# A change to a kernel

A Trainium2 kernel in Tile. Each change is traced through the code before it is run; then its result is given, and at the end why.

## The inputs

From the reference program:

~~~python
D_MODEL = 2048
BATCH = 1
SEQ = 256
DEPTH = 1
CHUNK = 64
GDN_HEAD_DIM = 128
GDN_WIDTH = D_MODEL // 2
GDN_HEADS = GDN_WIDTH // GDN_HEAD_DIM
SC_WIDTH = D_MODEL - GDN_WIDTH
GDN_CONV = 4
SC_CONV = 3
FFN_CONV = 3
N_MEM = 256
XATTN_HEADS = 4
XATTN_HEAD_DIM = D_MODEL // XATTN_HEADS
D_FF = ((8 * D_MODEL // 3 + 255) // 256) * 256
N_MIX_IN = 4 * GDN_WIDTH + 2 * GDN_HEADS + 3 * SC_WIDTH
EPS = 1e-6
Q_BLOCK = 128
HEAD_WIDTH = 128
MLA_HEADS = (D_MODEL // 2) // HEAD_WIDTH
MLA_NOPE_DIM = 128
MLA_ROPE_DIM = 64
MLA_V_DIM = 128
MLA_QK_DIM = MLA_NOPE_DIM + MLA_ROPE_DIM
MLA_Q_RANK = 768
MLA_KV_RANK = 512
MLA_WIDTH = MLA_HEADS * MLA_V_DIM
FOX_HEADS = (D_MODEL // 2) // HEAD_WIDTH
FOX_HEAD_DIM = HEAD_WIDTH
FOX_WIDTH = FOX_HEADS * FOX_HEAD_DIM
D_MIX = MLA_WIDTH + FOX_WIDTH
ROPE_THETA = 10000.0
NORM_EPS = 1e-6
IN_SPLITS = (MLA_Q_RANK, MLA_KV_RANK, MLA_ROPE_DIM, MLA_WIDTH,
             FOX_WIDTH, FOX_WIDTH, FOX_WIDTH, FOX_HEADS, FOX_WIDTH)
def setup_inputs(seed=0):
    out = dict(first_inputs(seed))
    for name, value in second_inputs(seed + 1).items():
        if name != "x":
            out[name + "_2"] = value
    return out
def setup_inputs(seed=0):
    import zlib
    import numpy as np
    out = dict(_drawn_inputs(seed))
    spreads = {}
    factors = {'gdn_out_norm': 7.736,
     'xattn_norm': 8.0,
     'mem_norm': 8.0,
     'ffn_norm': 4.529,
     'g_q_latent_2': 8.0,
     'g_kv_latent_2': 6.037,
     'g_post_2': 30.931,
     'b_forget_2': 64.0}
    for name, (base, spread) in spreads.items():
        noise = np.random.default_rng([zlib.crc32(name.encode()), seed]).standard_normal(out[name].shape)
        drawn = base * np.exp(spread * noise) if base else spread * noise
        out[name] = __import__('jax').numpy.asarray(drawn.astype(out[name].dtype))
    for name, factor in factors.items():
        out[name] = (out[name] * factor).astype(out[name].dtype)
    return out
~~~

## The kernel

This version passes the check below. Parts that the changes do not touch are left out, as marked.

~~~python
import math
from contextlib import ExitStack
import numpy as np
import concourse.bass as bass
import concourse.tile as tile
from concourse import mybir
F32 = mybir.dt.float32
F32R = mybir.dt.float32r
I32 = mybir.dt.int32
AF = mybir.ActivationFunctionType
ALU = mybir.AluOpType
AX = mybir.AxisListType
PSUM = bass.MemoryType.PSUM
MUL, ADD, SUB, MAXI, MINI = ALU.mult, ALU.add, ALU.subtract, ALU.max, ALU.min
P = 128
TOK = 256
D = 2048
KD = D // P
EPS = 1e-6
DFF = 5632
NFF = DFF // P
BIG = 1.0e30
_C = {}
_n = 0
for _name, _w in (
    ("mix", 16), ("xat", 16), ("memn", 16), ("ffn", 16), ("fin", 16), ("pre", 16),
    ("gconv", 96), ("sconv", 24), ("fconv", 264), ("gout", 1), ("gq", 6), ("gkv", 4),
    ("alog", 8), ("dtb", 8), ("bf", 8), ("invf", 1), ("sign", 1), ("hpi", 1),
):
    _C[_name] = (_n, _w)
    _n += _w
NCOL = _n
LEVELS = (16, 32, 64)
NMAT = 4 + len(LEVELS) + 2
MEM_AT = 100
WARM = 5
SECTIONS = ((0, 16), (16, 32), (32, 44))
class Ev:
    def __init__(self):
        self.ok = False
class XT(Ev):
    def __init__(self, b=None):
        super().__init__()
        if b is not None:
            self.make(b)
    def make(self, b):
        self.t = b.S("x", dt=F32R)
        self.hi = self.t[:, 0:TOK]
        self.lo = self.t[:, TOK : 2 * TOK]
class Job(list):
    def __init__(self):
        super().__init__()
        self.st = {"joined": False}
    def join(self):
        self.st["joined"] = len(self) == 2
        return self
class Half:
    def __init__(self, b, n):
        self.b, self.sl, self.ok = b, {}, [False] * n
    def __getitem__(self, i):
        if i // 2 not in self.sl:
            self.sl[i // 2] = self.b.S("hf")
        return self.sl[i // 2][:, (i % 2) * TOK : (i % 2 + 1) * TOK]
    def slab(self, j):
        self[2 * j]
        return self.sl[j]
def fl(ap):
    return ap.bitcast(F32)
def r3(ap, n):
    return ap.rearrange("p (a b) -> p a b", a=n)
def bc(col, n):
    return col.unsqueeze(2).to_broadcast([P, col.shape[1], n])
def bcm(mat, n):
    return mat.unsqueeze(1).to_broadcast([P, n, mat.shape[1]])
def block_rows(d):
    return bass.AP(tensor=d.tensor, offset=0, ap=[[P, P], [P * P + P, 4], [1, P]])
def block_diag(d):
    return bass.AP(tensor=d.tensor, offset=0, ap=[[16 * P + 16, 32], [P, 16], [1, 16]])
class Builder:
    LOOK_HI = 3
    LOOK_LO = 2
    NRAW = 8
    def __init__(self, ctx, tc, A):
        self.tc, self.nc, self.A = tc, tc.nc, A
        nc = self.nc
        self.V, self.AC, self.G, self.T = nc.vector, nc.scalar, nc.gpsimd, nc.tensor
        self.cp = ctx.enter_context(tc.tile_pool(name="cp", bufs=1))
        self.wp = ctx.enter_context(tc.tile_pool(name="wp", bufs=1))
        self.sp = ctx.enter_context(tc.tile_pool(name="sp", bufs=1))
        self.mp = ctx.enter_context(tc.tile_pool(name="mp", bufs=4, space=PSUM))
        self.dp = ctx.enter_context(tc.tile_pool(name="dp", bufs=1, space=bass.MemoryType.DRAM))
        self.qp = ctx.enter_context(tc.tile_pool(name="qp", bufs=4, space=PSUM))
        self.n = 0
        self.gens, self.fresh, self.posts = [], [], []
        self.psfree, self.mmlive = 4, 0
    def _t(self, pool, w, tag, bufs, nm, dt):
        self.n += 1
        return pool.tile([P, w], dt, tag=tag, bufs=bufs, name=f"{nm}{self.n}")
    def S(self, nm, dt=F32):
        return self._t(self.sp, 512, "s", 55, nm, dt)
    def H(self, nm):
        return self._t(self.sp, TOK, "h", 18, nm, F32)
    def Cc(self, nm):
        return self._t(self.sp, 16, "c", 40, nm, F32)
    def ps(self):
        assert self.psfree > 0
        self.psfree -= 1
        return self._t(self.qp, 512, "q", 4, "ps", F32)
    def psdone(self, n=1):
        self.psfree += n
    def pre(self):
        while not self.pres:
            yield
        return self.pres.pop(0)
    def col(self, name, i=0, n=1):
        o = _C[name][0] + i
        return self.cst[:, o : o + n]
    def add(self, gen):
        self.fresh.append(gen)
    def step(self):
        for g in list(self.gens):
            try:
                next(g)
            except StopIteration:
                self.gens.remove(g)
        self.gens += self.fresh
        self.fresh = []
    def need(self, ev):
        n = 0
        while not ev.ok:
            self.run_posts()
            self.step()
            n += 1
            assert n < 300, "work that never gets ready"
    def run_posts(self):
        while self.posts and all(e.ok for e in self.posts[0][0]):
            _, g = self.posts.pop(0)
            try:
                next(g)
                self.fresh.append(g)
            except StopIteration:
                pass
    def unit(self, src, F, mm, post=None):
        return (src, F, mm, post)
    def mmbank(self):
        n = 0
        while self.mmlive >= 4:
            self.run_posts()
            if self.mmlive >= 4:
                self.step()
            n += 1
            assert n < 300, "no bank gets free"
        self.mmlive += 1
        return self._t(self.mp, 512, "m", 4, "mm", F32)
    def rel(self):
        self.mmlive -= 1
    def highs(self, ps, hi, j0, xs, k0, n, first):
        for j in range(n):
            x = xs[k0 + j]
            self.need(x)
            self.T.matmul(ps, hi[:, (j0 + j) * P : (j0 + j + 1) * P], x.t, start=first and j == 0, stop=False)
    def lows(self, ps, lo, j0, xs, k0, n):
        for j in range(n):
            self.T.matmul(ps[:, 0:TOK], lo[:, (j0 + j) * P : (j0 + j + 1) * P], xs[k0 + j].hi,
                          start=False, stop=False)
    def blocks(self, ps, hi, lo, j0, xs, k0, n, first, last, held=()):
        m = n - 1 if last else n
        self.highs(ps, hi, j0, xs, k0, m, first)
        if last:
            self.need(xs[k0 + m])
        for h in held:
            self.lows(ps, *h)
        self.lows(ps, lo, j0, xs, k0, n)
        if last:
            self.T.matmul(ps, hi[:, (j0 + m) * P : (j0 + m + 1) * P], xs[k0 + m].t, start=first and m == 0, stop=True)
    def merge(self, ps, out):
        t = self.H("mg")
        self.AC.copy(t, ps[:, TOK:])
        yield
        self.V.tensor_tensor(out, ps[:, 0:TOK], t, ADD)
        self.rel()
    def times(self, ps, out, R):
        t = self.H("ms")
        yield from self.merge(ps, t)
        while not R.ok:
            yield
        dst = out
        if not isinstance(out, bass.AP):
            dst = yield from out
        self.V.tensor_tensor(dst, t, R.b, MUL)
        return dst
    def scaled_pre(self, ps, R):
        pre = []
        def get():
            pre.append((yield from self.pre()))
            return pre[0][:, 4:]
        yield from self.times(ps, get(), R)
        return pre[0]
    def jobB(self, w, ui, parts, xs, post, srcs=None):
        units, k0 = Job(), 0
        st = units.st
        K = sum(parts)
        for i, nk in enumerate(parts):
            def mm(hi, lo, k0=k0, nk=nk):
                if k0 == 0:
                    st["ps"] = self.mmbank()
                    if st["joined"]:
                        self.highs(st["ps"], hi, 0, xs, 0, nk, True)
                        st["held"] = [(lo, 0, xs, 0, nk)]
                        return
                self.blocks(st["ps"], hi, lo, 0, xs, k0, nk, k0 == 0, k0 + nk == K, st.pop("held", ()))
            last = i == len(parts) - 1
            pf = (lambda: [((), post(st["ps"]))]) if last else None
            src = self.A[w][ui + i] if srcs is None else srcs[i]
            units.append(self.unit(src, nk * P, mm, pf))
            k0 += nk
        return units
    def jobB_pair(self, w, ui, nk, xs, posts):
        st = {}
        def mm(hi, lo):
            for n in range(2):
                st[n] = self.mmbank()
                self.blocks(st[n], hi, lo, n * nk, xs, 0, nk, True, True)
        pf = lambda: [((), posts[n](st[n])) for n in range(2)]
        return [self.unit(self.A[w][ui], 2 * nk * P, mm, pf)]
    def jobA(self, w, ui, K, xs, post, ready=(), early=None):
        st, units, held = {}, [], []
        n = K // 2
        def half(hi, lo, i, t):
            for j in range(2):
                k = 2 * i + j
                x = xs[k]
                self.need(x)
                c, s, ps = slice(j * 512, (j + 1) * 512), slice(t * P, (t + 1) * P), st["ps"][t]
                self.T.matmul(ps, x.hi[:, s], hi[:, c], start=k == 0, stop=False)
                self.T.matmul(ps, x.hi[:, s], lo[:, c], start=False, stop=False)
                self.T.matmul(ps, x.lo[:, s], hi[:, c], start=False, stop=k == K - 1)
        for i in range(n):
            def mm(hi, lo, i=i):
                if i == 0:
                    st["ps"] = [self.mmbank(), self.mmbank()]
                half(hi, lo, i, 0)
                held.append((hi, lo, i))
                if early and n - 1 > i >= n - self.LOOK_LO - 2:
                    return
                if early and i == n - 1:
                    for _ in early(st["ps"][0]):
                        pass
                while held:
                    half(*held.pop(0), 1)
            last = i == n - 1
            pf = (lambda: [(ready, post(st["ps"]))]) if last else None
            units.append(self.unit(self.A[w][ui + i], 1024, mm, pf))
        return units
    @staticmethod
    def skew(jobs, m):
        out = []
        for i in range(max(len(j) for j in jobs[:m])):
            for j in jobs[:m]:
                if i < len(j):
                    out.append(j[i])
        for j in jobs[m:]:
            out += j.join()
        return out
    def load(self, i):
        if i < len(self.units):
            src, F = self.units[i][:2]
            r = self._t(self.wp, 1024, "raw", self.NRAW, "raw", F32)
            self.nc.sync.dma_start(r[:, 0:F], src[:, 0:F])
            self.raw[i] = r
    def split_hi(self, i):
        if i < len(self.units):
            F = self.units[i][1]
            hi = self._t(self.wp, 1024, "whi", self.LOOK_HI + 1, "whi", F32R)
            self.AC.copy(hi[:, 0:F], self.raw[i][:, 0:F])
            self.whi[i] = hi
    def split_lo(self, i):
        if i < len(self.units):
            F = self.units[i][1]
            lo = self._t(self.wp, 1024, "wlo", self.LOOK_LO + 2, "wlo", F32R)
            self.V.tensor_tensor(lo[:, 0:F], self.raw.pop(i)[:, 0:F], fl(self.whi[i][:, 0:F]), SUB)
            self.wlo[i] = lo
            self.load(i + self.NRAW)
    def stream(self, units, hooks):
        for i in range(len(self.whi), self.LOOK_HI):
            self.split_hi(i)
        for i in range(len(self.wlo), self.LOOK_LO):
            self.split_lo(i)
        for i, u in enumerate(units):
            self.split_hi(i + self.LOOK_HI)
            self.split_lo(i + self.LOOK_LO)
            for h in hooks.get(id(u), ()):
                h()
            u[2](self.whi.pop(i), self.wlo.pop(i))
            if u[3] is not None:
                self.posts += u[3]()
            self.run_posts()
            self.step()
        while self.posts or self.gens or self.fresh:
            self.run_posts()
            self.step()
    def split(self, src, x, s=slice(0, TOK)):
        self.AC.copy(x.hi[:, s], src)
        self.V.tensor_tensor(x.lo[:, s], src, fl(x.hi[:, s]), SUB)
    def rsq(self, v, w):
        y, q = self.Cc("ry")[:, 0:w], self.Cc("rq")[:, 0:w]
        self.AC.activation(y, v, AF.Sqrt)
        yield
        self.V.reciprocal(y, y)
        self.V.tensor_tensor(q, y, y, MUL)
        self.V.scalar_tensor_tensor(q, q, -0.5, v, MUL, MUL)
        self.V.scalar_tensor_tensor(y, q, 1.5, y, ADD, MUL)
        return y
    def split_tile(self, src):
        hi, lo = self.S("th", dt=F32R), self.S("tl", dt=F32R)
        self.AC.copy(hi, src)
        self.V.tensor_tensor(lo, src, fl(hi), SUB)
        return hi, lo
    def mm3(self, ps, a, b, first, last):
        self.T.matmul(ps, a[0], b[0], start=first, stop=False)
        self.T.matmul(ps, a[0], b[1], start=False, stop=False)
        self.T.matmul(ps, a[1], b[0], start=False, stop=last)
    def sums(self, accs):
        yield
        while self.psfree < 1:
            yield
        ps = self.ps()
        for i, a in enumerate(accs):
            a = a if isinstance(a, list) else [a]
            for t in range(2):
                for j, b in enumerate(a):
                    self.T.matmul(ps[:, 2 * i + t : 2 * i + t + 1], b[:, t * P : (t + 1) * P],
                                  self.ones[:, 0:1], start=j == 0, stop=j == len(a) - 1)
        return ps
    def spread(self, cols, n):
        w = self.S("dg")
        for i in range(n):
            self.V.tensor_scalar(w[:, i * P : (i + 1) * P], self.ones, cols[:, i : i + 1], None, MUL)
        yield
        yield
        while self.psfree < 1:
            yield
        ps = self.ps()
        for i in range(n):
            self.T.transpose(ps[:, i * P : (i + 1) * P], w[:, i * P : (i + 1) * P], self.ident)
        return ps
    def g_rms(self, R, acc, width):
        ps = yield from self.sums([acc])
        yield
        v = self.Cc("v")[:, 0:2]
        self.V.tensor_scalar(v, ps[:, 0:2], 1.0 / width, EPS, MUL, ADD)
        self.psdone()
        R.c = yield from self.rsq(v, 2)
        ps = yield from self.spread(R.c, 2)
        yield
        R.b = self.H("rb")
        self.AC.copy(R.b, ps[:, 0:TOK])
        self.psdone()
        R.ok = True
    def prep(self, src, gain, x, acc, first):
        self.AC.activation(x.hi, src, AF.Identity, scale=gain)
        if first:
            self.AC.activation(acc, src, AF.Square)
        else:
            sq = self.H("sq")
            self.AC.activation(sq, src, AF.Square)
            self.G.tensor_tensor(acc, acc, sq, ADD)
        yield
        self.V.scalar_tensor_tensor(x.lo, src, gain, fl(x.hi), MUL, SUB)
        x.ok = True
    def conv(self, pre, taps, K):
        t = self.H("cv")
        o = 4 - (K - 1)
        yield
        self.AC.activation(t, pre[:, o : o + TOK], AF.Identity, scale=taps[:, 0:1])
        yield
        for j in range(1, K):
            self.V.scalar_tensor_tensor(t, pre[:, o + j : o + j + TOK], taps[:, j : j + 1], t, MUL, ADD)
        self.pres.append(pre)
        return t
    def constants(self):
        nc, A = self.nc, self.A
        self.cst = self.cp.tile([P, NCOL], F32, name="cst")
        self.mats = self.cp.tile([P, NMAT * P], F32, name="mats")
        self.neg = self.cp.tile([P, 3 * P], F32, name="neg")
        self.mixg = self.cp.tile([P, KD], F32, name="mixg")
        nc.scalar.dma_start(self.mixg, A["cst"][:, 0:KD])
        m = lambda i: self.mats[:, i * P : (i + 1) * P]
        self.ident, self.ones, self.upper, self.causal = m(0), m(1), m(2), m(3)
        self.lev = [m(4 + i) for i in range(len(LEVELS))]
        self.eye16 = self.mats[:, (NMAT - 2) * P :]
        self.pres = [self.cp.tile([P, 4 + TOK], F32, name=f"pre{i}") for i in range(4)]
        for p in self.pres:
            self.G.memset(p[:, 0:4], 0.0)
    def late_constants(self):
        self.nc.sync.dma_start(self.mats, self.A["mats"])
        self.nc.sync.dma_start(self.cst, self.A["cst"])
    def bias(self):
        for i in (0, 2):
            self.G.tensor_copy(self.neg[:, i * P : (i + 1) * P], self.causal)
        self.G.memset(self.neg[:, P : 2 * P], 0.0)
    def first_x(self):
        nc = self.nc
        self.xs = [XT(self) for _ in range(KD)]
        raws = [self.S("xr") for _ in range(8)]
        def get(j, q):
            q.dma_start(raws[j], self.A["xT"][:, j * 512 : (j + 1) * 512])
        get(0, nc.sync)
        get(1, nc.scalar)
        self.load(0)
        get(3, nc.scalar)
        get(2, nc.sync)
        warm = self.Cc("warm")
        self.V.memset(warm, 0.0)
        self.AC.activation(warm, warm, AF.Identity)
        z = self.zero = self.S("zero")
        self.V.memset(z, 0.0)
        ps = self.ps()
        for _ in range(WARM):
            self.T.matmul(ps[:, 0:TOK], z[:, 0:P], z[:, 0:TOK], start=True, stop=True)
        self.psdone()
        self.load(1)
        for j in (4, 5):
            get(j, nc.sync)
        self.load(2)
        for j in (6, 7):
            get(j, nc.sync)
        for i in range(3, self.NRAW):
            self.load(i)
            if i == 4:
                self.late_constants()
        src = [raws[k // 2][:, (k % 2) * TOK : (k % 2 + 1) * TOK] for k in range(KD)]
        for k in range(KD):
            g, x = self.mixg[:, k : k + 1], self.xs[k]
            self.AC.activation(x.hi, src[k], AF.Identity, scale=g)
            self.V.scalar_tensor_tensor(x.lo, src[k], g, fl(x.hi), MUL, SUB)
            x.ok = True
            if k in (1, 7, 9):
                self.split_hi((1, 7, 9).index(k))
            if k in (7, 9):
                self.split_lo((7, 9).index(k))
        self.add(self.g_first(raws))
    def g_first(self, raws):
        sqs = []
        yield
        for j in range(8):
            sqs.append(self.S("sq"))
            self.AC.activation(sqs[j], raws[j], AF.Square)
            if 0 < j < 4:
                self.G.tensor_tensor(sqs[0], sqs[0], sqs[j], ADD)
            if j > 4:
                self.V.tensor_tensor(sqs[4], sqs[4], sqs[j], ADD)
            yield
        acc = sqs[0]
        self.G.tensor_tensor(acc, acc, sqs[4], ADD)
        self.bias()
        yield
        yield
        acc = [acc[:, i * TOK : (i + 1) * TOK] for i in range(2)]
        yield from self.g_rms(self.r_mix, acc, D)
        self.r2_mix = self.H("r2")
        self.G.tensor_tensor(self.r2_mix, self.r_mix.b, self.r_mix.b, MUL)
    def softplus(self, z, w):
        m, n, y, e = (self.Cc("sp")[:, 0:w] for _ in range(4))
        V = self.V
        V.tensor_scalar(m, z, 0.0, None, MAXI)
        V.scalar_tensor_tensor(n, z, -1.0, z, MUL, MINI)
        self.AC.activation(y, n, AF.Exp)
        yield
        V.tensor_scalar(n, y, 1.0, None, ADD)
        V.tensor_scalar(e, n, -1.0, None, ADD)
        V.tensor_tensor(e, y, e, SUB)
        self.AC.activation(y, n, AF.Ln)
        V.tensor_tensor(m, m, e, ADD)
        yield
        V.tensor_tensor(m, m, y, ADD)
        return m
    def p_ba(self, ps):
        V, AC = self.V, self.AC
        r = self.H("ba")
        yield from self.times(ps, r, self.r_mix)
        yield
# ... lines 483 to 491 left out
        V.tensor_copy(b3, q3[:, :, 0:8])
        V.tensor_tensor(z3, q3[:, :, 32:40], bcm(self.col("dtb", 0, 8), 2), ADD)
        self.psdone()
        n, m = self.Cc("n"), self.Cc("m")
# ... lines 496 to 499 left out
        ea = self.Cc("ea")[:, 0:8]
        AC.activation(ea, self.col("alog", 0, 8), AF.Exp)
        sp = yield from self.softplus(z, 16)
        V.tensor_scalar(n, n, 1.0, None, ADD)
# ... lines 504 to 516 left out
        G = self.gG
        V.tensor_copy(G, q[:, 0:16])
        ed = self.Cc("ed")
        V.tensor_tensor(ed, q[:, 16:32], G, SUB)
        self.psdone()
        V.tensor_scalar(ed, ed, 0.0, None, MINI)
# ... lines 523 to 525 left out
        for g in range(2):
            for t in range(2):
# ... lines 528 to 530 left out
                e = self.S("E")
                V.tensor_tensor(r3(e, 4), r3(q, 4), bc(c, P), SUB)
                self.psdone()
                V.scalar_tensor_tensor(e, e, -1.0, e, MUL, MINI)
# ... lines 535 to 538 left out
    def p_qkv(self, j, h, dst):
        def post(ps):
            pre = yield from self.scaled_pre(ps, self.r_mix)
            t = yield from self.conv(pre, self.col("gconv", j * 4, 4), 4)
            yield
            self.AC.activation(dst[h], t, AF.Silu)
            dst.ok[h] = True
        return post
    def p_z(self, dst, h):
        def post(ps):
            t = self.H("z")
            yield from self.times(ps, t, self.r_mix)
            yield
            self.AC.activation(dst[h], t, AF.Silu)
            dst.ok[h] = True
        return post
    def g_gdn(self, g, t, done, base):
        V, AC, G, T = self.V, self.AC, self.G, self.T
        dma = self.nc.sync.dma_start
        qT, kT, vT, zT = self.qT[g], self.kT[g], self.vT[g], self.zT[g]
        hs = slice(t * P, (t + 1) * P)
        h4 = range(4)
        c = lambda h: slice(h * P, (h + 1) * P)
        lo, hi = lambda h: slice(h * P, h * P + 64), lambda h: slice(h * P + 64, (h + 1) * P)
        gs = slice(t * 8 + g * 4, t * 8 + g * 4 + 4)
        def get(n=1):
            while self.psfree < n:
                yield
            return [self.ps() for _ in range(n)]
        while not (self.gates.ok and all(kT.ok) and all(qT.ok)):
            yield
        E = self.dec[g, t]
        pk, pq = yield from get(2)
        for h in h4:
            T.matmul(pk[:, c(h)], kT[h][:, hs], kT[h][:, hs], start=True, stop=True)
# ... lines 574 to 584 left out
        G.tensor_tensor(r3(kq, 4), r3(kq, 4), bcm(self.upper, 4), MUL)
        pk, pq = yield from get(2)
        for h in h4:
            T.transpose(pk[:, c(h)], kT[h][:, hs], self.ident)
# ... lines 589 to 591 left out
        ktm, sq = self.S("ktm"), self.S("sq")
        AC.copy(ktm, pk)
        AC.activation(sq, pk, AF.Square)
        qss = self.Cc("qss")[:, 0:4]
# ... lines 596 to 603 left out
        while not all(vT.ok):
            yield
        (pv,) = yield from get(1)
        for h in h4:
            T.transpose(pv[:, c(h)], vT[h][:, hs], self.ident)
# ... lines 609 to 618 left out
        if t == 0:
            G.tensor_tensor(r3(kd, 4), r3(ktm, 4), bc(self.gD[:, gs], P), MUL)
        else:
            V.tensor_tensor(c1, c1, self.gE[:, gs], MUL)
            G.tensor_tensor(r3(kd, 4), r3(ktm, 4), bc(c1, P), MUL)
# ... lines 624 to 627 left out
        L = self.S("L")
# ... lines 629 to 635 left out
        X = self.S("X")
# ... lines 637 to 640 left out
        for s in range(len(LEVELS)):
            last = s == len(LEVELS) - 1
            (pt,) = yield from get(1)
            for h in h4:
                T.transpose(pt[:, c(h)], X[:, c(h)], self.ident)
            yield
            Y = self.S("Y")
            AC.copy(Y, pt)
            self.psdone()
            yield
            (p1,) = yield from get(1)
            for h in h4:
                if last:
                    T.matmul(p1[0:64, hi(h)], A[64:P, lo(h)], Y[64:P, hi(h)], start=True, stop=True)
                else:
                    T.matmul(p1[:, c(h)], L[:, c(h)], Y[:, c(h)], start=True, stop=True)
            if s + 2 < len(LEVELS):
                L = self.S("L")
# ... lines 659 to 661 left out
            if last:
                AC.copy(r3(ms, 4)[0:64, :, 64:P], r3(p1, 4)[0:64, :, 64:P])
            else:
                AC.copy(ms, p1)
            self.psdone()
            yield
            (py,) = yield from get(1)
            for h in h4:
                if last:
                    T.matmul(py[0:64, hi(h)], X[0:64, lo(h)], ms[0:64, hi(h)], start=True, stop=True)
                else:
                    T.matmul(py[:, c(h)], ms[:, c(h)], X[:, c(h)], start=True, stop=True)
            yield
            if last:
                y3 = r3(Y, 4)[0:64, :, 64:P]
                V.tensor_tensor(y3, y3, r3(py, 4)[0:64, :, 64:P], SUB)
            else:
                V.tensor_tensor(X, X, py, SUB)
            self.psdone()
            yield
        if t == 0:
            (pu,) = yield from get(1)
            for h in h4:
                T.matmul(pu[:, c(h)], Y[:, c(h)], vb[:, c(h)], start=True, stop=True)
# ... lines 686 to 765 left out
    def g_base(self, base):
        V = self.V
# ... lines 768 to 773 left out
        spent = 0
# ... lines 775 to 784 left out
    def g_groups(self):
        zero = self.zero
        self.dA = [self.dp.tile([4 * P + 4, P], F32, name=f"dA{t}") for t in range(2)]
        self.dX = [self.dp.tile([4 * P + 4, P], F32, name=f"dX{t}") for t in range(2)]
# ... lines 789 to 806 left out
        def post_c(ps):
            self.scc[f] = self.H("scc")
            yield from self.merge(ps, self.scc[f])
        def post_h(ps):
            t = self.H("sch")
            yield from self.merge(ps, t)
            pre = yield from self.pre()
            self.V.tensor_tensor(t, t, self.scc[f], MUL)
            yield
            self.G.tensor_tensor(pre[:, 4:], t, self.r2_mix, MUL)
            yield
            t = yield from self.conv(pre, self.col("sconv", f * 3, 3), 3)
            self.scv[f] = t
        def post_b(ps):
            b = self.H("scb")
            yield from self.times(ps, b, self.r_mix)
            while f not in self.scv:
                yield
            self.V.tensor_tensor(b, b, self.scv[f], MUL)
            x = self.y[8 + f] = XT(self)
            self.AC.copy(x.hi, b)
            yield
            self.V.tensor_tensor(x.lo, b, fl(x.hi), SUB)
            x.ok = True
# ... lines 831 to 834 left out
        def load(j):
            rs[j] = self.S("mr")
            self.nc.sync.dma_start(rs[j], self.A["memT"][:, j * 512 : (j + 1) * 512])
# ... lines 838 to 857 left out
    def p_scaled(self, dst, n, R):
        def post(ps):
            def get():
                return dst[n]
                yield
            yield from self.times(ps, get(), R)
            dst.ok[n] = True
            return
            yield
        return post
    def p_query(self, x):
        def post(ps):
            t = self.H("xq")
            yield from self.merge(ps, t)
            x.make(self)
            self.AC.copy(x.hi, t)
            yield
            self.V.tensor_tensor(x.lo, t, fl(x.hi), SUB)
            x.ok = True
        return post
    def p_plain(self, dst, n):
        def post(ps):
            yield from self.merge(ps, dst[n])
            dst.ok[n] = True
        return post
    def p_values(self, dst, n, R):
        def post(ps):
            for t in range(2):
                v = dst[t, n] = self.S("val")
                self.AC.activation(v, ps[t], AF.Identity, scale=R.c[:, t : t + 1])
                self.rel()
            return
            yield
        return post
    def p_resid(self, n, xs, gain, acc, after=None):
        def post(ps):
            r = self.res[n]
            self.V.tensor_tensor(r, ps[:, TOK:], r, ADD)
            self.V.tensor_tensor(r, ps[:, 0:TOK], r, ADD)
            self.rel()
            xs[n] = XT(self)
            yield from self.prep(r, self.col(gain, n), xs[n], acc, n == 0)
            if n == KD - 1:
                yield
                yield from after()
        return post
    def g_xhead(self, h):
        V, AC, T = self.V, self.AC, self.T
        Q = self.xq[h]
# ... lines 907 to 911 left out
        while not (all(x.ok for x in Q) and self.r_x.ok and self.psfree):
# ... lines 913 to 967 left out
    def p_gate(self, i):
        def post(ps):
            pre = yield from self.scaled_pre(ps, self.r_f)
            t = yield from self.conv(pre, self.col("fconv", i * 3, 3), 3)
            yield
            self.AC.activation(t, t, AF.Silu)
            self.fg[i] = t
        return post
    def p_up(self, i):
        def post(ps):
            pre = yield from self.scaled_pre(ps, self.r_f)
            t = yield from self.conv(pre, self.col("fconv", (NFF + i) * 3, 3), 3)
            while i not in self.fg:
                yield
            self.V.tensor_tensor(t, t, self.fg[i], MUL)
            x = self.u[i]
            self.AC.copy(x.hi, t)
            yield
            self.V.tensor_tensor(x.lo, t, fl(x.hi), SUB)
            x.ok = True
        return post
    def p_down(self, n, last):
        def post(ps):
            r = self.res[n]
            self.V.tensor_tensor(r, ps[:, TOK:], r, ADD)
            self.V.tensor_tensor(r, ps[:, 0:TOK], r, ADD)
            self.rel()
            if not last:
                return
            x = self.x2[n] = XT(self)
            gf, g12 = self.col("fin", n), self.g12[:, n : n + 1]
            self.AC.activation(x.hi, r, AF.Identity, scale=g12)
            first = n == 0
            s1, s2 = (self.acc1, self.acc2) if first else (self.H("s1"), self.H("s2"))
            self.AC.activation(s1, r, AF.Square)
            self.AC.activation(s2, r, AF.Square, scale=gf)
            yield
            self.V.scalar_tensor_tensor(x.lo, r, g12, fl(x.hi), MUL, SUB)
            x.ok = True
            if not first:
                self.G.tensor_tensor(self.acc1, self.acc1, s1, ADD)
                self.G.tensor_tensor(self.acc2, self.acc2, s2, ADD)
            self.G.tensor_scalar(r, r, gf, None, MUL)
            if n == KD - 1:
                yield
                yield from self.g_two_norms()
        return post
    def g_two_norms(self):
        V = self.V
# ... lines 1017 to 1038 left out
    def g_turn(self):
        dma = self.nc.sync.dma_start
        d = self.dp.tile([D, TOK], F32, name="turn")
# ... lines 1042 to 1064 left out
        def post(ps):
            z = self.H("lat")
            yield from self.merge(ps, z)
            x = xs[n] = XT(self)
            g = self.col(gain, n)
            self.AC.activation(x.hi, z, AF.Identity, scale=g)
            sq = acc if n == 0 else self.H("lsq")
            self.AC.activation(sq, z, AF.Square)
            if n:
                self.G.tensor_tensor(acc, acc, sq, ADD)
            yield
            self.V.scalar_tensor_tensor(x.lo, z, g, fl(x.hi), MUL, SUB)
            x.ok = True
            if n == count - 1:
                while not self.rr.ok:
                    yield
                q = yield from self.sums([acc])
                yield
                v = self.Cc("lv")[:, 0:2]
                self.V.scalar_tensor_tensor(v, q[:, 0:2], 1.0 / width, self.epsv2, MUL, ADD)
                self.psdone()
                R.c = yield from self.rsq(v, 2)
                q = yield from self.spread(R.c, 2)
                yield
                R.b = self.H("lrb")
                self.AC.copy(R.b, q[:, 0:TOK])
                self.psdone()
                R.ok = True
        return post
    def g_rope_tables(self):
        V, AC = self.V, self.AC
# ... lines 1096 to 1113 left out
        AC.activation(self.sin, a, AF.Sin, scale=self.col("sign"))
        V.scalar_tensor_tensor(n, a, -1.0, a, MUL, MAXI)
        AC.activation(self.cos, n, AF.Sin, scale=-1.0, bias=self.col("hpi"))
# ... lines 1117 to 1132 left out
    def p_rf(self, ps):
        V = self.V
# ... lines 1135 to 1150 left out
        sp = yield from self.softplus(z, 16)
# ... lines 1152 to 1164 left out
    def p_qrope(self, j):
        def post(ps):
            r, q, z = self.H("qr"), self.H("qq"), [self.qr[2 * j + i] for i in range(2)]
            for i in range(2):
                self.G.memset(z[i][64 - 64 * i : 128 - 64 * i], 0.0)
            yield from self.merge(ps, r)
            yield
            yield from self.rope(r, q, [z[i][64 * i : 64 * i + 64] for i in range(2)])
            for i in range(2):
                self.qr.ok[2 * j + i] = True
        return post
    def g_head(self, score, vals, hcol, out, i, mla):
        V, AC, T = self.V, self.AC, self.T
# ... lines 1178 to 1223 left out
        while not (all(k in vals for k in ((0, i // 4), (1, i // 4))) and self.psfree):
# ... lines 1225 to 1233 left out
        out.ok[hcol] = True
    def g_chain(self, gens):
        for g in gens:
            yield from g
    def mla_score(self, h):
        def score(ps):
            kn, qn, kr, qr = self.kn[h], self.qn[h], self.kr, self.qr[h]
            for t, a, w in ((0, 0, P), (1, P, TOK)):
                s = slice(t * P, (t + 1) * P)
                self.T.matmul(ps[:, a : a + w], qn[:, s], kn[:, 0:w], start=True, stop=False)
                self.T.matmul(ps[:, a : a + w], qr[:, s], kr[:, 0:w], start=False, stop=True)
        score.ready = lambda: (self.kn.ok[h] and self.qn.ok[h] and self.qr.ok[h] and self.kr_ev.ok
                               and self.F_q.ok and self.rsq_ok())
        return score
    def rsq_ok(self):
        if not self.scaled:
            self.V.tensor_scalar(self.keep[:, 6:8], self.F_q.c, 192.0 ** -0.5, None, MUL)
            self.scaled = True
        return True
    def fox_score(self, h):
        def score(ps):
            k, q = self.fk[h], self.fq[h]
            for t, a, w in ((0, 0, P), (1, P, TOK)):
                s = slice(t * P, (t + 1) * P)
                self.T.matmul(ps[:, a : a + w], q[:, s], k[:, 0:w], start=True, stop=True)
        score.ready = lambda: self.fk.ok[h] and self.fq.ok[h]
        return score
    def p_outgate(self, i):
        def post(ps):
            g = self.H("og")
            yield from self.times(ps, g, self.rr)
            yield
            self.AC.activation(g, g, AF.Silu)
            while not self.oat.ok[i]:
                yield
            self.V.tensor_tensor(g, g, self.oat[i], MUL)
            x = self.y2[i]
            self.AC.copy(x.hi, g)
            yield
            self.V.tensor_tensor(x.lo, g, fl(x.hi), SUB)
            x.ok = True
        return post
    def p_last(self, n):
        def post(ps):
            if n == 0:
                self.ss = self.Cc("ss")
            for t in range(2):
                self.last_part(ps[t], t, n)
            if n == 2:
                warm = self.Cc("warm")
                self.AC.activation(warm[:, 0:1], self.ones[:, 0:1], AF.Sqrt)
            return
            yield
        return post
    def last_part(self, ps, t, n):
        o = self.og[t, n] = self.S("o")
        sq = self.S("sq")
        self.AC.activation(sq, ps, AF.Square, accum_out=self.ss[:, 4 * t + n : 4 * t + n + 1])
        self.V.tensor_tensor(o, ps, self.gpost[n], MUL)
        self.rel()
    def g_out(self, ps, t):
        V, AC, G = self.V, self.AC, self.G
        self.last_part(ps, t, 3)
        v = self.Cc("v")[:, 0:1]
        V.tensor_reduce(v, self.ss[:, 4 * t : 4 * t + 4], AX.X, ADD)
        V.tensor_scalar(v, v, 1.0 / D, EPS, MUL, ADD)
        r = yield from self.rsq(v, 1)
        for m in range(4):
            o, x = self.og[t, m], self.xt[t, m]
            V.scalar_tensor_tensor(o, o, r, x, MUL, ADD)
            q = self.nc.scalar if m % 2 and t else self.nc.sync
            q.dma_start(self.A["out"][t * P : (t + 1) * P, m * 512 : (m + 1) * 512], o)
    @staticmethod
    def order(gd, zz, sc):
        return gd[0:12] + zz[0:4] + sc[0:6] + gd[12:24] + zz[4:8] + sc[6:]
    def build(self):
        A = self.A
        self.constants()
        keep = self.cp.tile([P, 96], F32, name="keep")
# ... lines 1313 to 1322 left out
        def at(u, f):
            hooks.setdefault(id(u), []).append(f)
        class Lazy(dict):
            def __init__(s, b):
                super().__init__()
                s.b = b
            def __missing__(s, k):
                n = 0
                while k not in s:
                    s.b.run_posts()
                    s.b.step()
                    n += 1
                    assert n < 400, "an operand that is never made"
                return s[k]
        self.y, self.xm = Lazy(self), Lazy(self)
        self.raw = {}
        h8 = (8, 8)
        W = "w_mix_in"
# ... lines 1341 to 1366 left out
        def load_res():
            for j in range(8):
                self.nc.sync.dma_start(self.res.slab(j), A["xT"][:, j * 512 : (j + 1) * 512])
        def after_x():
            yield from self.g_rms(self.r_x, self.acc_x, D)
            self.rs_x = self.keep[:, 8:10]
            self.V.tensor_scalar(self.rs_x, self.r_x.c, 512.0 ** -0.5, None, MUL)
        def after_f():
            yield from self.g_rms(self.r_f, self.acc_f, D)
        def resid(n, xs, gain, accname, after):
            def post(ps):
                if n == 0:
                    setattr(self, accname, self.H(accname))
                yield from self.p_resid(n, xs, gain, getattr(self, accname), after)(ps)
            return post
        jobs = [self.jobB("w_mix_out", 2 * n, h8, self.y, resid(n, self.x1, "xat", "acc_x", after_x))
# ... lines 1383 to 1394 left out
        for n in range(16):
            a, b = A["w_xo"][2 * n], A["w_xo"][2 * n + 1]
            parts, srcs = ((8, 4, 4), [a, b[:, 0:512], b[:, 512:]]) if n < 4 else (h8, [a, b])
            xo.append(self.jobB("w_xo", 0, parts, self.xo, resid(n, self.x3, "ffn", "acc_f", after_f),
                                srcs=srcs))
        units += self.skew(xo, 4)
        self.u = {}
        for si, (a, b) in enumerate(SECTIONS):
            jobs = []
            for i in range(a, b):
                def mk(i=i):
                    self.u[i] = XT(self)
# ... lines 1407 to 1409 left out
                jobs += [jg, ju]
            units += self.skew(jobs, 3 if si == 0 else 1)
            n_ = b - a
            class Sec:
                def __init__(s, a):
                    s.a = a
                def __getitem__(s, k):
                    return self.u[s.a + k]
            last = si == len(SECTIONS) - 1
            base = sum(2 * 16 for x in SECTIONS[:si])
            parts = (8, n_ - 8)
            down = []
            for n in range(16):
                down.append(self.jobB("w_ffn_down", base + 2 * n, parts, Sec(a), self.p_down_(n, last)))
            d = self.skew(down, 4)
            if si == 0:
                at(d[0], lambda: self.add(self.g_rope_tables()))
            units += d
        W = "w_in_2"
        rr = (self.rr,)
        kvl, ql = Lazy(self), Lazy(self)
        def lat(n, count, xs, gain, name, R, width):
            def post(ps):
                if n == 0:
                    setattr(self, name, self.H(name))
                yield from self.p_lat(n, count, xs, gain, getattr(self, name), R, width)(ps)
            return post
        pj = lambda n, post: self.jobB(W, 2 * n, h8, self.x2, post)
# ... lines 1438 to 1443 left out
        def mk_kr():
            self.kr = self.H("kr")
# ... lines 1446 to 1460 left out
        def mla():
            hs = [self.g_head(self.mla_score(h), self.mv, h, self.oat, h, True) for h in range(8)]
            self.add(self.g_chain(hs[0::2]))
            self.add(self.g_chain(hs[1::2]))
# ... lines 1465 to 1470 left out
        def mk_y(i):
            def f():
                self.y2[i] = XT(self)
            return f
        gates = [pj(11 + n if n < 8 else 27 + n, self.p_outgate(n)) for n in range(16)]
        def fox():
            hs = [self.g_head(self.fox_score(h), self.fvv, 8 + h, self.oat, h, False) for h in range(8)]
            self.add(self.g_chain(hs[0::2]))
            self.add(self.g_chain(hs[1::2]))
        at(units[-6], fox)
        for n, j in enumerate(gates):
            at(j[1], mk_y(n))
            units += j.join()
        self.og, self.gpost = {}, []
        def load_gpost():
            for n in range(4):
                g = self.S("gp")
                self.nc.sync.dma_start(g, A["gpost"][:, n * 512 : (n + 1) * 512])
                self.gpost.append(g)
        at(gates[12][0], load_gpost)
        for n in range(3):
            units += self.jobA("w_out_2", 8 * n, 16, self.y2, self.p_last(n))
        units += self.jobA("w_out_2", 24, 16, self.y2, lambda ps: self.g_out(ps[1], 1),
                           early=lambda ps: self.g_out(ps, 0))
        self.units = units
        self.whi, self.wlo = {}, {}
        self.first_x()
        self.xs_l[:] = self.xs
        self.xs = None
        self.g12 = self.cp.tile([P, 16], F32, name="g12")
        self.V.tensor_tensor(self.g12, self.col("fin", 0, 16), self.col("pre", 0, 16), MUL)
        self.stream(units, hooks)
    def p_down_(self, n, last):
        def post(ps):
            if last and n == 0:
                self.acc1, self.acc2 = self.H("a1"), self.H("a2")
            yield from self.p_down(n, last)(ps)
        return post
def emit(tc, A):
    with ExitStack() as ctx:
        b = Builder(ctx, tc, A)
        with tc.manual_schedule():
            b.build()
def _colmajor(v, n):
    return np.ascontiguousarray(np.asarray(v, np.float32).reshape(n, P).T)
def _b(w):
    w = np.asarray(w)
    K, N = w.shape
    kt = K // P
    t = w.reshape(kt, P, N // P, P).transpose(2, 1, 0, 3)
    n = t.shape[0]
    return np.ascontiguousarray(t.reshape(n, P, kt // 8, 8 * P).transpose(0, 2, 1, 3)).reshape(-1, P, 8 * P)
def _a(w):
    w = np.asarray(w)
    K, N = w.shape
    t = w.reshape(K // P // 2, 2, P, N // 512, 512).transpose(3, 0, 2, 1, 4)
    return np.ascontiguousarray(t).reshape(-1, P, 1024)
def pack(i):
# ... lines 1529 to 1533 left out
    def put(name, a):
        s, w = _C[name]
        c[:, s : s + w] = a
    for n, k in (("mix", "mix_norm"), ("xat", "xattn_norm"), ("memn", "mem_norm"), ("ffn", "ffn_norm"),
                 ("fin", "final_norm"), ("pre", "g_pre_2")):
        put(n, _colmajor(f(i[k]).reshape(-1), 16))
    taps = lambda a: f(a).reshape(f(a).shape[0], -1, P).transpose(2, 1, 0).reshape(P, -1)
# ... lines 1541 to 1598 left out
def kernel(**inputs):
    import concourse.bacc as bacc
    from concourse.bass_utils import run_bass_kernel_spmd
    arrays = pack(inputs)
    nc = bacc.Bacc("TRN2", target_bir_lowering=False, num_devices=1)
    A = {k: nc.dram_tensor(k, v.shape, mybir.dt.from_np(v.dtype), kind="ExternalInput").ap()
         for k, v in arrays.items()}
    A["out"] = nc.dram_tensor("out", (TOK, D), F32, kind="ExternalOutput").ap()
    with tile.TileContext(nc) as tc:
        emit(tc, A)
    r = run_bass_kernel_spmd(nc, [arrays], core_ids=[0])
    return r.results[0]["out"].reshape(1, TOK, D)
~~~

## The check

Each version is built for the chip and then run in the instruction-level simulator with its race detector on. The run must end, and the outputs must be finite and agree with the reference within bounds. A version can fail by a data race, a semaphore race, a deadlock, NaN or inf, wrong values, a read of memory that it has not written, or a refusal by the build. The simulator fills memory that was never written with NaN and refuses most reads of bytes that still belong to an earlier tile. Tile gives a tile its slot at its first write; tiles of one tag take their slots in the order in which the code first writes them, while other ready work may be reordered; a deadlock over slots is found when the kernel is built.

## Change 1, to the kernel above

~~~diff
--- before.py
+++ after.py
@@ -33,7 +33,7 @@
 LEVELS = (16, 32, 64)
 NMAT = 4 + len(LEVELS) + 2
 MEM_AT = 100
-WARM = 5
+WARM = 6
 SECTIONS = ((0, 16), (16, 32), (32, 44))
 class Ev:
     def __init__(self):
@@ -47,6 +47,13 @@
         self.t = b.S("x", dt=F32R)
         self.hi = self.t[:, 0:TOK]
         self.lo = self.t[:, TOK : 2 * TOK]
+class Meter:
+    COST = {"scalar_tensor_tensor": 0.5, "tensor_tensor": 0.45, "tensor_reduce": 0.4, "activation": 0.45, "copy": 0.45}
+    def __init__(self, eng):
+        self.eng, self.spent = eng, 0.0
+    def __getattr__(self, name):
+        self.spent += self.COST.get(name, 0.2)
+        return getattr(self.eng, name)
 class Job(list):
     def __init__(self):
         super().__init__()
@@ -77,13 +84,14 @@
 def block_diag(d):
     return bass.AP(tensor=d.tensor, offset=0, ap=[[16 * P + 16, 32], [P, 16], [1, 16]])
 class Builder:
+    SPARE = (1.55, 1.7)
     LOOK_HI = 3
     LOOK_LO = 2
     NRAW = 8
     def __init__(self, ctx, tc, A):
         self.tc, self.nc, self.A = tc, tc.nc, A
         nc = self.nc
-        self.V, self.AC, self.G, self.T = nc.vector, nc.scalar, nc.gpsimd, nc.tensor
+        self.V, self.AC, self.G, self.T = Meter(nc.vector), Meter(nc.scalar), nc.gpsimd, nc.tensor
         self.cp = ctx.enter_context(tc.tile_pool(name="cp", bufs=1))
         self.wp = ctx.enter_context(tc.tile_pool(name="wp", bufs=1))
         self.sp = ctx.enter_context(tc.tile_pool(name="sp", bufs=1))
@@ -92,6 +100,7 @@
         self.qp = ctx.enter_context(tc.tile_pool(name="qp", bufs=4, space=PSUM))
         self.n = 0
         self.gens, self.fresh, self.posts = [], [], []
+        self.left = [0.0, 0.0]
         self.psfree, self.mmlive = 4, 0
     def _t(self, pool, w, tag, bufs, nm, dt):
         self.n += 1
@@ -118,13 +127,22 @@
     def add(self, gen):
         self.fresh.append(gen)
     def step(self):
-        for g in list(self.gens):
+        m = (self.V, self.AC)
+        for i in range(2):
+            self.left[i] = min(self.left[i] + self.SPARE[i], self.SPARE[i])
+        now, self.fresh = self.fresh + self.gens, []
+        new = now[: len(now) - len(self.gens)]
+        self.gens += new
+        for g in now:
+            for i in range(2):
+                self.left[i] -= m[i].spent
+                m[i].spent = 0.0
+            if min(self.left) <= 0:
+                return
             try:
                 next(g)
             except StopIteration:
                 self.gens.remove(g)
-        self.gens += self.fresh
-        self.fresh = []
     def need(self, ev):
         n = 0
         while not ev.ok:
@@ -272,13 +290,16 @@
         if i < len(self.units):
             F = self.units[i][1]
             hi = self._t(self.wp, 1024, "whi", self.LOOK_HI + 1, "whi", F32R)
-            self.AC.copy(hi[:, 0:F], self.raw[i][:, 0:F])
+            self.nc.scalar.copy(hi[:, 0:F], self.raw[i][:, 0:F])
             self.whi[i] = hi
-    def split_lo(self, i):
+    def split_lo(self, i, parts=1):
         if i < len(self.units):
             F = self.units[i][1]
+            cuts = [(j * F // parts, (j + 1) * F // parts) for j in range(parts)]
             lo = self._t(self.wp, 1024, "wlo", self.LOOK_LO + 2, "wlo", F32R)
-            self.V.tensor_tensor(lo[:, 0:F], self.raw.pop(i)[:, 0:F], fl(self.whi[i][:, 0:F]), SUB)
+            r, h = self.raw.pop(i), fl(self.whi[i])
+            for c in cuts:
+                self.nc.vector.tensor_tensor(lo[:, c[0] : c[1]], r[:, c[0] : c[1]], h[:, c[0] : c[1]], SUB)
             self.wlo[i] = lo
             self.load(i + self.NRAW)
     def stream(self, units, hooks):
@@ -405,11 +426,10 @@
         raws = [self.S("xr") for _ in range(8)]
         def get(j, q):
             q.dma_start(raws[j], self.A["xT"][:, j * 512 : (j + 1) * 512])
-        get(0, nc.sync)
-        get(1, nc.scalar)
         self.load(0)
-        get(3, nc.scalar)
-        get(2, nc.sync)
+        get(0, nc.scalar)
+        for j in (1, 2, 3):
+            get(j, nc.sync)
         warm = self.Cc("warm")
         self.V.memset(warm, 0.0)
         self.AC.activation(warm, warm, AF.Identity)
@@ -432,13 +452,17 @@
         src = [raws[k // 2][:, (k % 2) * TOK : (k % 2 + 1) * TOK] for k in range(KD)]
         for k in range(KD):
             g, x = self.mixg[:, k : k + 1], self.xs[k]
-            self.AC.activation(x.hi, src[k], AF.Identity, scale=g)
+            if k == 0:
+                self.split_hi(0)
+            if k in (2, 3):
+                self.V.tensor_scalar(x.hi, src[k], g, None, MUL)
+            else:
+                self.AC.activation(x.hi, src[k], AF.Identity, scale=g)
             self.V.scalar_tensor_tensor(x.lo, src[k], g, fl(x.hi), MUL, SUB)
             x.ok = True
-            if k in (1, 7, 9):
-                self.split_hi((1, 7, 9).index(k))
             if k in (7, 9):
-                self.split_lo((7, 9).index(k))
+                self.split_hi((7, 9).index(k) + 1)
+                self.split_lo((7, 9).index(k), 2 if k == 7 else 1)
         self.add(self.g_first(raws))
     def g_first(self, raws):
         sqs = []
@@ -458,6 +482,7 @@
         yield
         acc = [acc[:, i * TOK : (i + 1) * TOK] for i in range(2)]
         yield from self.g_rms(self.r_mix, acc, D)
+        self.V.tensor_tensor(self.g12, self.col("fin", 0, 16), self.col("pre", 0, 16), MUL)
         self.r2_mix = self.H("r2")
         self.G.tensor_tensor(self.r2_mix, self.r_mix.b, self.r_mix.b, MUL)
     def softplus(self, z, w):
@@ -1498,7 +1523,6 @@
         self.xs_l[:] = self.xs
         self.xs = None
         self.g12 = self.cp.tile([P, 16], F32, name="g12")
-        self.V.tensor_tensor(self.g12, self.col("fin", 0, 16), self.col("pre", 0, 16), MUL)
         self.stream(units, hooks)
     def p_down_(self, n, last):
         def post(ps):
~~~

### Trace

1. Hunks in order.
 - `WARM` 5→6: one more matmul into the same `q` bank.
 - `Meter` wraps the vector and scalar engines. It adds a cost per attribute lookup and returns the engine's own method.
 - `SPARE` and `left` are Python numbers only.
 - `step` now has a budget, runs `fresh` before `gens`, and may return early. It alters the order in which tags `h`, `s`, `c`, `q` are used.
 - `split_hi` and `split_lo` go to `nc.scalar` and `nc.vector` directly. `split_lo` may cut its subtraction in two (tags `raw`, `whi`, `wlo`).
 - `first_x`: x DMA queues change, `split_hi(0)` comes at k=0, and `hi` of k=2,3 is made on the vector engine.
 - The `g12` product moves from `build` into `g_first`, after `g_rms`.

2. `WARM`. Each matmul has `start=True, stop=True` on `ps[:, 0:TOK]` from `z`, which `self.V.memset(z, 0.0)` fills. They share one engine and bank, and nothing reads the result. This closes.

3. `Meter`. `self.spent` and `self.eng` are set in `__init__`, so `__getattr__` fires only for engine methods, and the call receives unchanged operands. DMAs use `self.nc.scalar` or `self.nc.sync`, which are unwrapped. Local aliases (`V, AC = self.V, self.AC`) still count. No printed line uses the wrapper as an engine object in another way.

4. x loads. Before, `get` wrote `raws[0..3]` on two queues. Now `load(0)` is on sync, `get(0, nc.scalar)` follows the `mixg` DMA, and 1, 2, 3 go on sync. Then 4–7 are as before, so all eight `raws` are written once. Readers wait through Tile's tracked dependencies, so queue order is not relied on. The Trainium skill's DMA page says that DMAs are not ordered by their queue, and no line here needs that.

5. `split_hi` and `split_lo` in `first_x`. k=0 makes whi 0 from `raw[0]`. k=7: `(7,9).index(7)+1` = 1, then `split_lo(0, 2)`. k=9: `split_hi(2)`, `split_lo(1)`. Each lo finds its hi: 0 made at k=0, 1 at k=7. At the end `whi` holds 3 and `wlo` 2, so the fill loops of `stream` start at 3 and 2 and do nothing. The slots are 4 `whi`, 4 `wlo` and 8 `raw`. `load(8)` follows the last read of raw 0. The order of each tag is unchanged.

6. Cuts. With F=1024 and `parts=2`, the cuts are (0,512) and (512,1024); with one part, (0,F). The first F columns of `lo` are all covered, and `hi[:, 0:F]` was written. `fl(self.whi[i])` bitcasts a whole tile, as `split_tile` does with `fl(hi)`. The ranges do not overlap.

7. Vector-made `hi`. `self.V.tensor_scalar(x.hi, src[k], g, None, MUL)` takes an SBUF source and a [P,1] F32 scalar and writes F32R, a destination dtype that vector ops already write for `x.lo`. `lo = src*g - hi` repairs whatever rounding `hi` has, so the pair still sums to src·g. No PSUM is involved.

8. `g12`. Is `self.g12` defined before `g_first` uses it? `self.add(self.g_first(raws))` only queues the generator. `build` assigns `self.g12` after `first_x` and before `self.stream`, where the first `step` happens. `cst` is loaded by `late_constants`, called at i == 4. The reader is `p_down` with `last`, many sections later; units before it need `r_mix.ok`, and `g_first` carries on in the same resume past `g_rms` to the product. This closes.

9. `step`, mechanics. `now` is fresh followed by old gens; `new` is the fresh prefix; `self.gens += new` stores it even on an early return. `remove` works on `gens` while the loop walks `now`. Generators added during a step land in the new `fresh`. Nothing is lost or run twice.

10. First trips. `first_x` spends on the vector meter 16 × 0.5 for lo, 2 × 0.2 for hi and 2 × 0.2 for memsets: 8.8. Scalar: 15 × 0.45 = 6.75. Step 1: left = (1.55, 1.7), minus these gives (−7.25, −5.05), and it returns. Vector then goes −5.7, −4.15, −2.6, −1.05, 0.5, so `g_first` first runs at step 6. Each step adds budget, so debt always clears and the 300-trip assertions are not met by a standstill.

11. Are the 18 `h` slots exhausted while `r_mix` is late? `g_first` needs about 16 resumes, so `r_mix.ok` comes near step 21–22. At about two units a job, some 10 jobs then hold an `ms` tile, plus one or two `mg`, `rb` and `r2`: about 14. This is below 18, though closer than before. Afterwards four `pres` limit the convolutions. A qkv job costs about 0.45+0.45+1.5 = 2.4 vector units against 3.1 granted per two units. `p_z` jobs cost about 0.9, so the backlog shrinks. When merges starve, `mmbank` spins `step` until `rel`, which grants more budget and holds new jobs back. The gdn, `p_ba` and memory generators are partly left out, so their share cannot be summed.

12. Can a starved generator stop for ever? The list is walked from its front; a waiting generator yields at almost no cost (`while not ...: yield`), and a working one finishes. The tail is delayed, never excluded. PSUM tag `q` stays guarded by `psfree`, which counts in program order.

13. Does running fresh first break an order that had been implied? `p_lat` at n=0 writes `acc` after its merge, and n=1 adds to it. `post_h` reads `self.scc[f]`, which `post_c` fills after a yield. An inversion needs the earlier post denied at its own fresh step and again until the later post is fresh. At its own step it runs first when left is positive. A convolution of four taps costs 1.5 in one resume; from just above zero it leaves about −1.5, and +1.55 makes it positive again, so the fresh post still runs. A dearer resume in an unseen stretch of `g_gdn` could deny it once. `post_h` also has to find a free `pre`, which a backlog tends to remove; otherwise it drops behind `post_c` in `gens`.

14. End-of-chain sums. `p_lat`'s last n adds to `acc` before its yield and reaches `sums` only as an old generator, behind earlier n in `gens`. `p_down`'s n=15 needs further resumes behind n=14 before `g_two_norms`. `prep` writes or adds to `acc` before its first yield, inside `run_posts`, so it keeps post order. These close.

15. Weighing. The data changes close exactly. The remaining risk is the new order: the `h` slots around the late `r_mix` (a build deadlock), and `post_h` overtaking `post_c`. Neither follows from printed costs. The riskiest new access is the read of `self.scc[f]` in `post_h`, covered by `now, self.fresh = self.fresh + self.gens, []`, which lets `post_c` go first in its own step. The forecast is a pass, with a slot deadlock as the likeliest alternative.

Verdict before the run: it passes the check (chance of passing: 69 in 100).

### Result

The version deadlocked.

~~~text
DeadlockException: Deadlock detected!
Tile raw566_2802 (needed by I-2803, InstDMACopy from kernel.py::287) is waiting for a slot of tag 'raw' of pool 'wp' (bufs=8); all of that tag's slots are held by raw529_2582, raw533_2607, raw538_2640, raw542_2655, raw547_2690, raw551_2713, raw557_2747, raw561_2768.
Tile mm567_2804 (needed by I-2805, InstMatmult from kernel.py::179) is waiting for a slot of tag 'm' of pool 'mp' (bufs=4); all of that tag's slots are held by mm485_2381, mm530_2584, mm548_2692, mm558_2749.
Tile mg563_2795 (needed by I-2796, InstTensorCopy from kernel.py::196) is waiting for a slot of tag 'h' of pool 'sp' (bufs=18); all of that tag's slots are held by bt78_370, bw77_369, bz76_368, cv392_1942, cv506_2472, mg497_2442, mg535_2634, mg554_2741, ms414_2016, ms423_2073, ms436_2135, ms459_2252, r2169_815, rb168_812, sch543_2681, z479_2369, z510_2503, z524_2569.
If the tiles on a line above must be live at the same time, raise bufs= for their tag or give some of them another tag.
  line 1631, in kernel: with tile.TileContext(nc) as tc:
~~~

## Trying a fix

All 18 `h` slots are held when `mg563_2795` needs one; the `raw` and `m` lines stand behind it. Four are `ms` tiles, three are `mg`, three are `z`. They belong to posts stopped between resumes: `mg497` pairs with `mm485`, `mg535` with `mm530`, `mg554` with `mm548`. Their adds would write further `h` tiles. The change's early `return` in `step` stops posts while new units keep starting posts. A repair must bound the stopped posts; an added `h` slot costs 1024 bytes per partition, and the printed tiles leave less. So four live posts waive the budget, for background work too, since it frees `s` tiles. The message also shows `sch543` merged while `mg535`, likely its `post_c`, waits: `post_h` could read an unwritten `scc`. `p_lat` has that slip with `acc`; both get waits.

~~~diff
--- before.py
+++ after.py
@@ -102,4 +102,5 @@
         self.gens, self.fresh, self.posts = [], [], []
         self.left = [0.0, 0.0]
+        self.due = set()
         self.psfree, self.mmlive = 4, 0
     def _t(self, pool, w, tag, bufs, nm, dt):
@@ -134,9 +135,11 @@
         new = now[: len(now) - len(self.gens)]
         self.gens += new
+        late = len(self.due) > 3
         for g in now:
             for i in range(2):
-                self.left[i] -= m[i].spent
+                if not late:
+                    self.left[i] -= m[i].spent
                 m[i].spent = 0.0
-            if min(self.left) <= 0:
+            if not late and min(self.left) <= 0:
                 return
             try:
@@ -144,4 +147,5 @@
             except StopIteration:
                 self.gens.remove(g)
+                self.due.discard(g)
     def need(self, ev):
         n = 0
@@ -157,4 +161,5 @@
                 next(g)
                 self.fresh.append(g)
+                self.due.add(g)
             except StopIteration:
                 pass
@@ -830,10 +835,14 @@
                 yield
     def p_sc(self, kind, f):
+        joined = Ev()
         def post_c(ps):
             self.scc[f] = self.H("scc")
             yield from self.merge(ps, self.scc[f])
+            joined.ok = True
         def post_h(ps):
             t = self.H("sch")
             yield from self.merge(ps, t)
+            while not joined.ok:
+                yield
             pre = yield from self.pre()
             self.V.tensor_tensor(t, t, self.scc[f], MUL)
@@ -1091,4 +1100,6 @@
             z = self.H("lat")
             yield from self.merge(ps, z)
+            while n and 0 not in xs:
+                yield
             x = xs[n] = XT(self)
             g = self.col(gain, n)
~~~

With four or more live posts every generator gets one resume per `step`, as before the change, so the run of about a dozen stopped posts should not form. The two waits stop a younger post from reading `scc` or `acc` before its write. No tile is added. The risks are the first stretch, where `g_first` still starts late against 18 `h` slots, the 55 `s` slots if background work lags with few posts live, and left-out generators. A pass is somewhat likelier than not. Chance of passing: 62 in 100.

The patched version was refused by the build.

~~~text
AssertionError: an operand that is never made
  line 234, in mm: self.blocks(st["ps"], hi, lo, 0, xs, k0, nk, k0 == 0, k0 + nk == K, st.pop("held", ()))
  line 191, in blocks: self.highs(ps, hi, j0, xs, k0, m, first)
  line 182, in highs: x = xs[k0 + j]
  line 1371, in __missing__: assert n < 400, "an operand that is never made"
~~~

### A second try, on top of the first

The run shows no slot message, but tracing now ends before slots are checked, so the first cause is neither confirmed nor refuted; the patch fell short in its own wait. `__missing__` gave up after 400 steps on an operand of a `jobB` unit. Starvation hardly explains that: 400 steps grant 620 vector units. A standstill does. The patch made `joined` local to the scope that defines `post_c` and `post_h`. The surrounding lines are left out; the original passes `scc` and `scv` through `self`, so likely each post comes from its own call. `post_h` then waits on another `Ev` than the one `post_c` sets, `scv[f]` never appears, `post_b` waits and `self.y[8 + f]` is never made. The repair keeps the wait but records finished merges by `f` in one set on the builder, which holds for either layout and whatever type `scc` is.

~~~diff
--- before.py
+++ after.py
@@ -103,4 +103,5 @@
         self.left = [0.0, 0.0]
         self.due = set()
+        self.joined = set()
         self.psfree, self.mmlive = 4, 0
     def _t(self, pool, w, tag, bufs, nm, dt):
@@ -835,13 +836,12 @@
                 yield
     def p_sc(self, kind, f):
-        joined = Ev()
         def post_c(ps):
             self.scc[f] = self.H("scc")
             yield from self.merge(ps, self.scc[f])
-            joined.ok = True
+            self.joined.add(f)
         def post_h(ps):
             t = self.H("sch")
             yield from self.merge(ps, t)
-            while not joined.ok:
+            while f not in self.joined:
                 yield
             pre = yield from self.pre()
~~~

`post_c` and `post_h` now share the set under the same `f`, so `post_h` goes on once the merge is written, `scv` fills and `y` can be made. No tile is added. The slot repair has not yet been judged by a build: the 18 `h` and 55 `s` slots remain the risk, with the late `g_first` and background work in left-out lines behind them. That leaves a pass slightly likelier than not. Chance of passing: 60 in 100.

The patched version passed the check.

The pass confirms that the waiver at four live posts and the shared set build and keep the values in bounds; it was not run on a chip. It cures the fault for the check and gives up the budget, uncharged, in waived steps. "As before the change" is loose: new posts still run first. The second diff changes only where the finished merge is recorded, so its pass bears out that `post_c` and `post_h` of one `f` come from separate calls of `p_sc`; the lines that make these calls are left out. No run tested either wait alone. Tag `h` still lacks a counter like `psfree`.

## Why change 1 failed

The slots of a tag are handed out in the order of first writes, so a post must be resumed far enough to finish with its tiles before too many newer posts take theirs. Before the change each `step` resumed every listed generator once, which kept the unfinished posts few enough; `mmbank` bounds banks and `ps` bounds `q`, but nothing counts `h`.

On a chip. The build stops while the instructions are being ordered, so no program exists and nothing reaches a chip.

On a chip. The build stops while the instructions are being ordered, so no program exists and nothing reaches a chip.

The trace in hindsight. Step 12 went wrong: "The tail is delayed, never excluded." Fresh posts stand at the front and spend the vector and scalar budget, and the early `return` then skips generators behind them. Delay alone can fill 18 slots.

Step 11 asked the right question but counted only `ms`, `mg`, `rb` and `r2` around a late `r_mix`, reaching about 14. The message shows `rb168` and `r2169` already held, so the fatal backlog came after that point. The `z`, `cv` and `sch` tiles, printed in `p_z`, `conv` and `post_h`, were not counted. Its claim that "the backlog shrinks" was false: it left out the gdn generators, which draw on the same budget.

Step 13 examined the new order only for values, and looked for a dearer resume only in an unseen stretch. A printed one exists: in `g_rms` the end of `rsq` and the two products of `spread` spend 1.65 + 0.4 = 2.05 vector units in one resume, more than the 1.55 that a `step` grants. Step 15 named a slot deadlock as the likeliest alternative, yet tied the `h` slots to the late `r_mix`.

To carry over. When a scheduler of generators gains a budget with an early return, check which end of the list is starved and which pool slots the starved ones hold, counting every tile of the tag that has no counter guarding it.
